# A change to a kernel

A Trainium2 kernel in raw Bass. Each change is traced through the code before it is run; then its result is given, and at the end why.

## The inputs

From the reference program:

~~~python
D_MODEL = 1024
BATCH = 1
SEQ = 128
DEPTH = 1
DEC_BATCH = 1
DEC_SEQ = 256
PAST_LEN = 128
GRID_W = 64
EPS = 1e-6
N_MOD = 6
A_HEADS = 8
A_HEAD_DIM = 64
A_V_DIM = 2 * A_HEAD_DIM
A_QK_W = A_HEADS * 2 * A_HEAD_DIM
A_V_W = A_HEADS * A_V_DIM
Q_BLOCK = 128
ROPE_BASE = 10000.0
S_INNER = 2 * D_MODEL
S_HEADDIM = 64
S_HEADS = S_INNER // S_HEADDIM
S_GROUPS = 4
S_HPG = S_HEADS // S_GROUPS
S_STATE = 128
S_CONV = 3
S_CHUNK = 128
S_CONV_CH = S_INNER + 2 * S_GROUPS * S_STATE
N_EXPERTS = 16
EC_FACTOR = 2
D_FF = 2 * D_MODEL
IN_SIZES = (A_QK_W, A_QK_W, A_V_W, S_INNER, S_CONV_CH, 2 * S_HEADS, 2 * D_MODEL)
IN_SPLIT = tuple(sum(IN_SIZES[:i + 1]) for i in range(len(IN_SIZES) - 1))
IN_WIDTH = sum(IN_SIZES)
kernel_name = 'hybrid_diffattn_ssd_ec_diffusion_step'
~~~

The reference program's inputs, by name, type and shape:

~~~text
x_prompt: float32 [1, 128, 1024]
x_sample: float32 [1, 256, 1024]
cache_k: float32 [1, 1, 128, 8, 128]
cache_v: float32 [1, 1, 128, 8, 128]
state_ssd: float32 [1, 1, 2, 32, 64, 128]
c: float32 [1, 1024]
c_ctx: float32 [1024]
w_ada: float32 [1, 1024, 6144]
b_ada: float32 [1, 6144]
g_pre_mix: float32 [1, 1024]
g_post_mix: float32 [1, 1024]
g_pre_ffn: float32 [1, 1024]
g_post_ffn: float32 [1, 1024]
w_in: float32 [1, 1024, 10304]
lam_q1: float32 [1, 64]
lam_k1: float32 [1, 64]
lam_q2: float32 [1, 64]
lam_k2: float32 [1, 64]
w_subln: float32 [1, 128]
conv_w: float32 [1, 3, 3072]
conv_b: float32 [1, 3072]
dt_bias: float32 [1, 2, 32]
a_log: float32 [1, 2, 32]
d_skip: float32 [1, 32]
w_ssd_norm: float32 [1, 2048]
w_o_attn: float32 [1, 1024, 1024]
w_o_ssd: float32 [1, 2048, 1024]
w_out: float32 [1, 1024, 1024]
w_router: float32 [1, 1024, 16]
w_gate: float32 [1, 16, 1024, 2048]
w_up: float32 [1, 16, 1024, 2048]
w_down: float32 [1, 16, 2048, 1024]
~~~

## The kernel

This version passes the check below. Parts that the changes do not touch are left out, as marked.

~~~python
import math
from contextlib import ExitStack
import numpy as np
import concourse.bass as bass
from concourse import mybir
F32 = mybir.dt.float32
U32 = mybir.dt.uint32
ALU = mybir.AluOpType
ACT = mybir.ActivationFunctionType
AX = mybir.AxisListType
P = 128
NT = 3
NTOK = NT * P
D = 1024
KT = D // P
EPS = 1e-6
CW = 512
A_HEADS, A_HD, A_VD = 8, 64, 128
S_INNER, S_HEADS, S_HD, S_GROUPS, S_STATE = 2048, 32, 64, 4, 128
S_HPG = S_HEADS // S_GROUPS
# ... lines 21 to 24 left out
LAM_INIT = 0.8 - 0.6 * math.exp(-0.3 * 0)
Q0, K0, V0 = 0, 1024, 2048
Z0, X0, B0, C0 = 3072, 5120, 7168, 7680
DT0, GA0, GS0 = 8192, 8256, 9280
# ... lines 29 to 37 stand in the diff
    todo += [("w_in", GS0 + j * CW, 0) for j in range(2)]
    todo += [("w_o_ssd", j * CW, k) for j in range(2) for k in range(2)]
# ... lines 40 to 42 left out
    return todo
MIXER_CHUNKS = mixer_chunks()
# ... lines 45 to 50 stand in the diff
        mixer[n] = by_partition(np.asarray(inputs[name])[0, k * D:(k + 1) * D, c:c + CW])
    gate, up, down = (np.asarray(inputs[n])[0] for n in ("w_gate", "w_up", "w_down"))
# ... lines 53 to 62 left out
def shape_constants():
# ... lines 64 to 68 left out
    half, nf = A_HD // 2, A_HD // 4
# ... lines 70 to 78 left out
    axis = (i % A_HD) // half
    ang = pos[axis] * inv[i % nf][:, None]
    c[:, C_COS:C_COS + 2 * P] = np.cos(ang.astype(np.float32))
# ... lines 82 to 89 stand in the diff
        self.eng, self.sem, self.n = eng, sem, 0
# ... lines 91 to 95 left out
def build(nc, t_in, t_out, consts, scratch):
    ctx = ExitStack()
    with ctx:
# ... lines 99 to 101 left out
        def sem(name):
            if name not in sems:
                sems[name] = ctx.enter_context(nc.semaphore(name))
            return sems[name]
        def at(kib, *shape):
            n = int(np.prod(shape))
            off = int(kib * 256)
            assert off + n <= 53184, (kib, shape)
            v = arena[:, off:off + n]
            if len(shape) == 1:
                return v
            names = "abcd"[:len(shape)]
            return v.rearrange(f"p ({' '.join(names)}) -> p {' '.join(names)}",
                               **{k: s for k, s in zip(names[1:], shape[1:])})
        slots = [at(16 * s, KT, CW) for s in range(FF_SLOTS)]
        cst = at(96, C_END)
        ident, tri_f, tri_b = cst[:, C_ID:C_ID + P], cst[:, C_TF:C_TF + P], cst[:, C_TB:C_TB + P]
# ... lines 119 to 141 stand in the diff
        stat = small(48)
        neg_max, row_max, row_sum, inv_sum = small(2, 2), small(2, 2), small(2, 2), small(2, 2)
# ... lines 144 to 160 stand in the diff
        ytmp = at(84.75, 512)
        junk = at(86.75, 512)
        cbm = at(88.75, 2, 2, P)
        st_out = at(90.75, 2, 512)
        BC = at(134, 8, PAD)
        BTM = at(146.25, NT, 512)
# ... lines 167 to 170 left out
        qT = at(134, A_HEADS, NTOK)
        kT = at(146, A_HEADS, 512)
# ... lines 173 to 182 stand in the diff
        o_sb = at(83, 4, P)
# ... lines 184 to 205 left out
        xeT = at(170, KT, NE, CAP)
# ... lines 207 to 212 stand in the diff
        assert NM % 2 == 0
        AT = {}
# ... lines 215 to 224 left out
        def _(pe):
            n_p, n_x, n_w, n_t = [0], [0], [0], [0]
            AT["chunk_end"] = []
            def p_written():
                pe.wait_ge(sem("p_free"), n_p[0])
            def x_written():
                pe.wait_ge(sem("x_free"), n_x[0])
# ... lines 232 to 235 left out
                    pe.wait_ge(sem("p_free"), n + k - 4)
# ... lines 237 to 239 left out
            def x_bank():
                n = n_x[0]
                n_x[0] += 1
                if n >= 4:
                    pe.wait_ge(sem("x_free"), n - 3)
                return psum[:, 4 + n % 4]
            def x_done(mm):
                mm.then_inc(sem("x_ready"), 1)
# ... lines 248 to 254 stand in the diff
            def cm_tile(w, ct, src=None, last=False):
                src = h1T if src is None else src
# ... lines 257 to 272 left out
            def ada():
                w = chunk()
                b = p_bank()
                for k in range(KT):
                    q = k % 4
                    mm = pe.matmul(b[32 * q:32 * q + 32, :], cond[:, k, :], w[:, k, :], start=k < 4, stop=k >= 4,
                                   tile_position=(0, 32 * q))
                p_done(mm)
                chunk_used()
                ada_at.append(n_p[0])
            def ada_cm(j):
# ... lines 284 to 291 stand in the diff
            AT["ada_x"] = []
            def transposes(pairs):
                b = x_bank()
                at_ = 0
                for src in pairs:
                    rows, width = src.shape[0], int(np.prod(src.shape[1:]))
                    mm = pe.transpose(b[0:width, at_:at_ + rows], src, ident[0:rows, 0:rows])
# ... lines 299 to 318 stand in the diff
                    cm_tile(w, ct, last=ct == 3)
# ... lines 320 to 380 left out
            for u, (g, t) in enumerate(units):
                if t == 0:
# ... lines 383 to 392 stand in the diff
                x_done(mm)
                first, *others = beside(g, t)
                side(first)
                if t == 0:
                    for d in range(2):
# ... lines 398 to 406 stand in the diff
                    for d in range(2):
# ... lines 408 to 424 left out
                x_done(mm)
# ... lines 426 to 436 stand in the diff
            x_written()
# ... lines 438 to 454 left out
            def rope(i):
                pe.wait_ge(sem("p_free"), AT["q"] + i + 1)
# ... lines 457 to 459 left out
            for i in range(2 * A_HEADS):
# ... lines 461 to 463 left out
# ... lines 464 to 477 stand in the diff
                    tm_tile(w, t, last=t == 2)
            AT["v"] = n_p[0]
            pairs = [(h, t) for h in range(A_HEADS) for t in range(NT)]
            NA = len(pairs)
# ... lines 482 to 488 stand in the diff
# ... lines 489 to 524 left out
                    pe.wait_ge(sem("x_free"), aT_at[i - 3])
# ... lines 526 to 554 left out
                pe.wait_ge(sem("x_free"), h2_at[t])
# ... lines 556 to 605 left out
            with pe.Fori(0, NE // GE) as g:
# ... lines 607 to 649 left out
                for n, (t, half) in enumerate([(t, half) for t in range(NT) for half in range(2)]):
# ... lines 651 to 657 left out
# ... lines 658 to 668 stand in the diff
                sp.dma_start(slots[s].rearrange("p k n -> p (k n)"), expert_w[e, c]).then_inc(sem(f"ff_slot{s}"), 16)
            def wait_used(e, c):
                if c >= 8 and c % 2:
                    sp.wait_ge(sem(f"d_ready{(c - 8) // 2}"), e + 1)
                elif c % 2:
                    sp.wait_ge(sem("gu_ready"), e * 4 + (c // 2 + 1))
                else:
                    sp.wait_ge(sem("ff_used"), e * 6 + (c // 2 + 1))
            for c in range(12):
                if c == 0:
                    sp.wait_ge(sem("ssd_over"), 1)
                if c == 2:
                    sp.wait_ge(sem("attn_over"), 1)
                if c == 4:
                    sp.wait_ge(sem("p_ready"), AT["chunk_end"][NM - 1][1])
# ... lines 684 to 690 left out
# ... lines 691 to 703 stand in the diff
                pool.tensor_tensor(out, src, stat[:, 40:41], ALU.pow).then_inc(sem("pow_done"), 1)
            def store(dst, src, waits):
# ... lines 706 to 713 stand in the diff
            def load_cs(n):
                g, t = units[n // 2]
                if n >= 4:
                    pool.wait_ge(sem("x_ready"), AT["y"][n // 2 - 2])
# ... lines 718 to 731 stand in the diff
            def y_power(u):
                power(stat[:, 8 + u % 2:9 + u % 2], stat[:, 10 + u % 2:11 + u % 2], ("yms_ready", u + 1))
            for u, (g, t) in enumerate(units):
# ... lines 735 to 739 left out
                if t == 0:
# ... lines 741 to 757 stand in the diff
            pool.wait_ge(sem("p_ready"), AT["scores"][-1])
            pool.dma_start(x[:, 0, :], t_in["x_prompt"][0]).then_inc(sem("x_again"), 16)
            pool.dma_start(x[:, 1:3, :], t_in["x_sample"][0].rearrange("(t p) d -> p t d", p=P)).then_inc(sem("x_again"), 16)
            pool.wait_ge(sem("attn_over"), 1)
            pool.dma_start(wr, t_in["w_router"][0].rearrange("(k p) n -> p k n", p=P)).then_inc(sem("wr_in"), 16)
# ... lines 763 to 765 left out
            pool.wait_ge(sem("x_ready"), AT["dispatched"])
# ... lines 767 to 775 left out
        def _(act):
# ... lines 777 to 783 left out
            def p_free(ins):
                return ins.then_inc(sem("p_free"), 1)
            def t_write():
# ... lines 787 to 812 stand in the diff
                    act.wait_ge(sem("x_ready"), AT["ada_x"][j - 2])
# ... lines 814 to 819 stand in the diff
# ... lines 820 to 823 left out
                act.wait_ge(sem("p_free"), n_p[0])
                act.activation(cc, r[:, 1:PAD + 1], ACT.Identity, scale=vec_b[:, 24 + ch:25 + ch],
                               bias=vec_b[:, 72 + ch:73 + ch]).then_inc(sem("conv_in"), 1)
# ... lines 827 to 836 left out
                act.wait_ge(sem("p_free"), n)
                t_write()
                act.activation(th, zs2[:, g % 2, t, :], ACT.Tanh).then_inc(sem("t_ready"), 1)
            def items(todo):
                prev = None
                for it in [*todo, None]:
# ... lines 843 to 855 left out
                    if prev:
# ... lines 857 to 865 stand in the diff
            act.wait_ge(sem("dt_abs"), 1)
            act.activation(t_tot, tmp_a, ACT.Exp).then_inc(sem("dt_exp"), 1)
            act.activation(a_neg, a_neg, ACT.Exp).then_inc(sem("a_exp"), 1)
# ... lines 869 to 891 left out
                    act.wait_ge(sem("ssd_over"), 1)
# ... lines 893 to 932 left out
            act.wait_ge(sem("x_free"), AT["oTa"])
# ... lines 934 to 937 left out
                act.wait_ge(sem("p_free"), n_p[0])
                if t == 0:
                    act.wait_ge(sem("attn_over"), 1)
                act.activation(xn[:, t, :], y[:, t, :], ACT.Square, accum_out=stat[:, 32 + t:33 + t]).then_inc(sem("sq_ready"), 1)
                act.wait_ge(sem("xnew_ready"), t + 1)
                act.activation(xn[:, t, :], x[:, t, :], ACT.Square, accum_out=stat[:, 32 + t:33 + t]).then_inc(sem("sq_ready"), 1)
# ... lines 944 to 960 left out
            with act.Fori(0, NE // GE) as g:
                for i in range(GE):
# ... lines 963 to 966 left out
                    for j in range(2):
                        act.wait_ge(sem(f"d_ready{j}"), g * GE + (i + 1))
                        for q in range(2):
                            c0 = j * CW + q * 2 * P
                            for dst, lo in ((stage_s, 0), (stage_p, CAP_S)):
                                cp = act.activation(dst[CAP_S * i:CAP_S * (i + 1), c0:c0 + 2 * P],
                                                    psum[HALF * q + lo:HALF * q + lo + CAP_S, 5 + j, 0:2 * P], ACT.Copy)
                        cp.then_inc(sem(f"d_free{j}"), 1)
# ... lines 975 to 981 stand in the diff
        def _(dve):
            c = Count(dve, sem("dve_step"))
            n_x, n_t, n_c = [0], [0], [0]
            z_at = {}
            def x_take():
                n = n_x[0]
                n_x[0] += 1
                dve.wait_ge(sem("x_ready"), n + 1)
                return psum[:, 4 + n % 4]
            def x_free(ins):
                return ins.then_inc(sem("x_free"), 1)
            def link(ins):
                c.do(ins)
                c.settle()
            def x_settle():
# ... lines 997 to 1050 stand in the diff
            last.then_inc(sem("pads_ready"), 1)
# ... lines 1052 to 1068 left out
            def items(todo):
                prev = None
                for it in [*todo, None]:
# ... lines 1072 to 1080 left out
                        prev[0](*prev[1:])
# ... lines 1082 to 1088 stand in the diff
            dve.tensor_tensor(tmp_a, dt, cs, ALU.min).then_inc(sem("dt_abs"), 1)
            dve.wait_ge(sem("dt_exp"), 1)
            dve.tensor_scalar(cs, t_tot, 1.0, None, ALU.add).then_inc(sem("dt_one"), 1)
# ... lines 1092 to 1116 left out
            dve.wait_ge(sem("x_ready"), n_x[0])
# ... lines 1118 to 1128 left out
            def mean_square(u):
                dve.wait_ge(sem("ysq_ready"), u + 1)
                dve.tensor_scalar(stat[:, 10 + u % 2:11 + u % 2], stat[:, 36 + u % 2:37 + u % 2], 1.0 / 512, EPS,
                                  ALU.mult, ALU.add).then_inc(sem("yms_ready"), 1)
            def rstd_of(u):
                dve.wait_ge(sem("pow_done"), pw[0] + 1)
# ... lines 1135 to 1145 left out
            for u, (g, t) in enumerate(units):
# ... lines 1147 to 1149 left out
                if t == 0:
# ... lines 1151 to 1159 stand in the diff
                    last = dve.tensor_tensor(cbm[:, u % 2, d, :], b[:, 0:P], tri, ALU.mult)
                x_free(last)
                if t < 2:
                    if t == 1:
                        dve.wait_ge(sem("x_ready"), n_x[0])
# ... lines 1165 to 1185 left out
                if t == 0:
                    for d in range(2):
                        b = x_take()
                        if g:
                            dve.wait_ge(sem("stored"), 32 * g)
# ... lines 1191 to 1200 stand in the diff
                if u:
# ... lines 1202 to 1222 left out
            dve.wait_ge(sem("p_free"), AT["gs"])
            x_settle()
            dve.memset(lam_t[:, 6:7], 0.0).then_inc(sem("ssd_over"), 1)
            for i in range(KT):
                dve.wait_ge(sem("p_free"), AT["gs"] + i + 1)
                dve.scalar_tensor_tensor(mergedT[:, i, :], gsT[:, i, :], 1.0, proj_tmp[:, i % 2, :],
                                         ALU.add, ALU.mult).then_inc(sem("merged_ready"), 1)
            for i in range(2 * A_HEADS):
                h = i % A_HEADS
                b = x_take()
                dst = qT[:, h, P:NTOK] if i < A_HEADS else kT[:, h, 2 * P:4 * P]
                c.do(dve.tensor_tensor(dst, rope_raw[:, i % 2, :], cos_t, ALU.mult))
                x_free(dve.tensor_tensor(rope_tmp, b[:, 0:2 * P], sin_t, ALU.mult))
                c.settle()
# ... lines 1237 to 1248 stand in the diff
            for i in range(NA + 5):
# ... lines 1250 to 1258 left out
                    dve.wait_ge(sem("pow_done"), pw[0] + 1)
# ... lines 1260 to 1265 left out
                    dve.wait_ge(sem("p_free"), AT["scores"][j] + 2)
# ... lines 1267 to 1278 left out
                if 3 <= i <= NA + 2:
# ... lines 1280 to 1285 left out
                    dve.tensor_tensor_reduce(out=o_junk, in0=o_sb[:, j % 4, :], in1=o_sb[:, j % 4, :],
                                             scale=1.0 / A_VD, scalar=EPS, op0=ALU.mult, op1=ALU.add,
                                             accum_out=stat[:, 16 + j % 4:17 + j % 4]).then_inc(sem("oms_ready"), 1)
                if i >= 5:
                    j = i - 5
                    h, t = divmod(j, NT)
# ... lines 1292 to 1298 stand in the diff
                dve.wait_ge(sem("p_free"), AT["attn_end"] + i + 1)
                tv = proj_tmp[:, i % 2, :]
                link(dve.scalar_tensor_tensor(tv, gaT[:, i, :], 1.0, tv, ALU.add, ALU.mult))
                dve.tensor_tensor(mergedT[:, i, :], mergedT[:, i, :], tv, ALU.add).then_inc(sem("merged_ready"), 1)
# ... lines 1303 to 1319 left out
            def residual(m, r, signal, done, sq):
                for t in range(NT):
                    dve.wait_ge(sem("sq_ready"), sq + t + 1)
                    dve.tensor_scalar(stat[:, m + t:m + t + 1], stat[:, 32 + t:33 + t], 1.0 / D, EPS, ALU.mult, ALU.add)\
                       .then_inc(sem(signal), 1)
                for t in range(NT):
                    dve.wait_ge(sem("pow_done"), pw[0] + t + 1)
                    link(dve.scalar_tensor_tensor(y[:, t, :], y[:, t, :], stat[:, r + t:r + t + 1],
                                                  Gb[:, min(t, 1), :], ALU.mult, ALU.mult))
                    dve.tensor_tensor(x[:, t, :], x[:, t, :], y[:, t, :], ALU.add).then_inc(sem(done), 1)
                pw[0] += NT
            dve.wait_ge(sem("x_again"), 32)
            def mean_square(dst, src, n, signal):
                dve.wait_ge(sem("sq_ready"), n)
# ... lines 1334 to 1345 stand in the diff
            def tile_to_h2(t):
# ... lines 1347 to 1393 left out
                    dve.wait_ge(sem("x_ready"), n_x[0])
# ... lines 1395 to 1421 left out
            with dve.Fori(0, NE // GE) as g:
# ... lines 1423 to 1440 left out
                for n, (t, half) in enumerate([(t, half) for t in range(NT) for half in range(2)]):
                    dve.wait_ge(sem("comb_ready"), g * 6 + (n + 1))
# ... lines 1443 to 1473 stand in the diff
~~~

## The check

Each version is built for the chip and then run in the instruction-level simulator with its race detector on. The run must end, and the outputs must be finite and agree with the reference within bounds. A version can fail by a data race, a semaphore race, a deadlock, NaN or inf, wrong values, a read of memory that it has not written, or a refusal by the build. The simulator fills memory that was never written with NaN and refuses most reads of bytes that still belong to an earlier tile.

## Change 1, to the kernel above

~~~diff
--- before.py
+++ after.py
@@ -29,9 +29,11 @@
 PAD = NTOK + 1
 TOK = (0, P + 1, 2 * P + 1)
 FF_SLOTS = 6
-C_ID, C_TF, C_TB, C_PM, C_ON, C_COS, C_SIN, C_IO, C_SEL, C_END = 0, 128, 256, 384, 512, 640, 896, 1152, 1154, 1156
+C_ID, C_TF, C_TB, C_PM, C_ON, C_COS, C_SIN, C_IO, C_END = 0, 128, 256, 384, 512, 640, 896, 1152, 1154
+ADA_ORDER = (0, 2, 1, 3, 4, 5, 6, 7, 8, 9, 10, 11)
+V_A, V_B, V_DT, V_AL, V_DS, V_END = 0, 96, 209, 273, 337, 369
 def mixer_chunks():
-    todo = [("w_ada", j * CW, 0) for j in range(4)]
+    todo = [("w_ada", j * CW, 0) for j in ADA_ORDER[:4]]
     todo += [("w_in", B0, 0), ("w_in", C0, 0)]
     for g in range(S_GROUPS):
         todo += [("w_in", X0 + g * CW, 0), ("w_in", Z0 + g * CW, 0)]
@@ -45,6 +47,22 @@
 EC = 12
 def by_partition(block):
     return block.reshape(KT, P, -1).transpose(1, 0, 2).reshape(P, -1)
+def lay_out_small(inputs):
+    def col(name):
+        return np.asarray(inputs[name], np.float32).reshape(-1, P).T
+    def row(name):
+        return np.tile(np.asarray(inputs[name], np.float32).reshape(1, -1), (P, 1))
+    vectors = np.concatenate(
+        [col(n) for n in ("b_ada", "g_pre_mix", "g_post_mix", "g_pre_ffn", "g_post_ffn", "c_ctx", "c",
+                          "conv_w", "conv_b", "w_ssd_norm", "w_subln")]
+        + [row(n) for n in ("dt_bias", "a_log", "d_skip")], axis=1)
+    lam = np.concatenate([row(n) for n in ("lam_q1", "lam_k1", "lam_q2", "lam_k2")], axis=1)
+    x = np.concatenate([np.asarray(inputs["x_prompt"])[0], np.asarray(inputs["x_sample"])[0]])
+    x_cm = x.reshape(NTOK, KT, P).transpose(2, 1, 0).reshape(P, KT * NTOK)
+    h0 = np.asarray(inputs["state_ssd"])[0, 0].reshape(2, S_GROUPS, S_HPG * S_HD, S_STATE).transpose(0, 1, 3, 2)
+    ck = np.asarray(inputs["cache_k"])[0, 0].transpose(2, 1, 0)
+    return {n: np.ascontiguousarray(a) for n, a in
+            (("vectors", vectors), ("lam", lam), ("x_cm", x_cm), ("h0_cm", h0), ("ck_cm", ck))}
 def lay_out_weights(inputs):
     mixer = np.empty((len(MIXER_CHUNKS), P, KT * CW), np.float32)
     for n, (name, c, k) in enumerate(MIXER_CHUNKS):
@@ -82,8 +100,6 @@
     c[:, C_SIN:C_SIN + 2 * P] = np.sin(ang.astype(np.float32))
     c[:, C_IO] = i
     c[:, C_IO + 1] = i + P
-    for j in range(2):
-        c[:, C_SEL + j] = i % 32 == j
     return c
 class Count:
     def __init__(self, eng, sem):
@@ -119,23 +135,21 @@
         perm, ones = cst[:, C_PM:C_PM + P], cst[:, C_ON:C_ON + P]
         cos_t, sin_t = cst[:, C_COS:C_COS + 2 * P], cst[:, C_SIN:C_SIN + 2 * P]
         iota = cst[:, C_IO:C_IO + 2]
-        cond_rows = cst[:, C_SEL:C_SEL + 2]
         sm = [101.0]
         def small(*shape):
             v = at(sm[0], *shape)
             sm[0] += int(np.prod(shape)) / 256
             assert sm[0] <= 109
             return v
-        vec_a = small(96)
-        vec_b = small(113)
+        vecs = small(V_END)
+        vec_a, vec_b = vecs[:, V_A:V_B], vecs[:, V_B:V_DT]
+        dt_bias, a_neg, d_skip = vecs[:, V_DT:V_AL], vecs[:, V_AL:V_DS], vecs[:, V_DS:V_END]
         cond = at(109, KT, 32)
         mod = small(48, 2)
         aff1 = small(2 * KT, 2)
         aff2 = small(2 * KT, 2)
         gpost = small(2 * KT, 2)
         dt_w = at(203.5, KT, 64)
-        dt_bias, a_neg = small(64), small(64)
-        d_skip = small(S_HEADS)
         dt, cs, e_cs, dec_dt = small(NT, 64), small(NT, 64), small(NT, 64), small(NT, 64)
         e_tot, t_tot, tmp_a = small(NT, 64), small(NT, 64), small(NT, 64)
         lam_in, lam_t = at(58, 4, A_HD), small(8)
@@ -144,17 +158,17 @@
         route = small(8)
         h1T = at(110, KT, NTOK)
         mergedT = at(122, KT, NTOK)
-        x0 = at(32, NT, D)
-        rows_a, rows_b = at(44, P), at(44.5, P)
-        junk0, junk1 = at(46, D), at(50, D)
+        x_cm = at(32, KT, NTOK)
+        rdiag = at(44, NT, P)
+        cond_t = at(45.5, 32)
+        x_sq = at(46, KT, NTOK)
         raw2 = at(32, 2, PAD + 2)
         conv2 = at(35.25, 2, PAD)
         th = at(38.5, 512)
         xs = at(40.5, 4, PAD)
         xTM = at(46.75, NT, 512)
         zs2 = at(52.75, 2, NT, 512)
-        h0raw = at(64.75, 2, 4, P)
-        h0T = at(68.75, 2, 512)
+        h0T = at(64.75, 2, 2, 512)
         hT1 = at(72.75, 2, 512)
         xdec = at(76.75, 2, 512)
         y1 = at(80.75, 2, 512)
@@ -173,10 +187,8 @@
         vT = at(162, 4, D)
         oTa = at(178, A_HEADS, NTOK)
         gaT = at(190, KT, NTOK)
-        k_out = at(202, D)
         rope_raw = at(64, 2, 2 * P)
         rope_tmp = at(66, 2 * P)
-        ck_raw = at(67, D)
         prob = at(71, 2, 2, NTOK)
         amix = at(77, 2, NTOK)
         aT = at(80, 2, NTOK)
@@ -207,6 +219,7 @@
         Gb = at(199, 2, D)
         diag = at(194.5, 2, 4, P)
         mod_rows = at(89.25, 2, CW)
+        ada_slots = (slots[0], slots[1], slots[4], at(134, KT, CW))
         last_junk = at(32, D)
         mixer_w, expert_w, dt_cols = t_in["mixer_chunks"], t_in["expert_chunks"], t_in["dt_columns"]
         NM = len(MIXER_CHUNKS)
@@ -248,7 +261,10 @@
             def chunk():
                 n = n_w[0]
                 n_w[0] += 1
-                pe.wait_ge(sem(f"w_in_slot{n % 2}"), 16 * (n // 2 + 1))
+                if n in (2, 3):
+                    pe.wait_ge(sem(f"ada_in{n}"), 16)
+                    return ada_slots[n]
+                pe.wait_ge(sem(f"w_in_slot{n % 2}"), 16 * ((n - 2 if n > 3 else n) // 2 + 1))
                 return slots[n % 2]
             def chunk_used():
                 AT["chunk_end"].append(("p_ready", n_p[0]))
@@ -284,8 +300,7 @@
                 pe.wait_ge(sem("p_free"), ada_at[j])
                 b = x_bank()
                 for ct in range(4):
-                    mm = pe.matmul(b[:, 2 * ct:2 * ct + 2], mod_rows[:, j % 2, ct * P:(ct + 1) * P], cond_rows,
-                                   start=True, stop=True)
+                    mm = pe.transpose(b[:, ct * P:(ct + 1) * P], mod_rows[:, j % 2, ct * P:(ct + 1) * P], ident)
                 x_done(mm)
                 AT["ada_x"].append(n_x[0])
             ada_at = []
@@ -299,20 +314,26 @@
                     at_ += rows
                 x_done(mm)
             pe.wait_ge(sem("const_in"), 16)
-            pe.wait_ge(sem("rows_a_in"), 16 * 7)
-            transposes([rows_a[0:96, :]])
-            pe.wait_ge(sem("rows_b_in"), 16 * 4)
-            transposes([rows_b[0:113, :]])
+            pe.wait_ge(sem("x_sq_ready"), 1)
+            b = x_bank()
+            for t in range(NT):
+                for k in range(KT):
+                    mm = pe.matmul(b[:, t:t + 1], x_sq[:, k, t * P:(t + 1) * P], ones[:, 0:1],
+                                   start=k == 0, stop=k == KT - 1)
+            x_done(mm)
             pe.wait_ge(sem("cond_ready"), 1)
-            for j in range(4):
+            ada()
+            pe.wait_ge(sem("rdiag_ready"), NT)
+            b = x_bank()
+            for t in range(NT):
+                mm = pe.matmul(b[:, t * P:(t + 1) * P], ones, rdiag[:, t, :], start=True, stop=True)
+            x_done(mm)
+            for j in range(1, 4):
                 ada()
-                if j:
-                    ada_cm(j - 1)
+                ada_cm(j - 1)
             ada_cm(3)
-            pe.wait_ge(sem("xn_ready"), NT)
-            for k in range(KT):
-                transposes([x0[:, t, k * P:(k + 1) * P] for t in range(NT)])
-            x_written()
+            pe.wait_ge(sem("h1_dve"), 4 + 4)
+            pe.wait_ge(sem("h1_act"), 4)
             for _ in range(2):
                 w = chunk()
                 for ct in range(4):
@@ -383,10 +404,6 @@
                     pe.wait_ge(sem("t_used"), x_items[g])
                     for tt in range(NT):
                         transposes([xs[:, c, TOK[tt]:TOK[tt] + P] for c in range(4)])
-                    for d in range(2):
-                        pe.wait_ge(sem(f"h0_in_d{d}"), 16 * (g + 1))
-                        transposes([h0raw[:, d, c, :] for c in range(4)])
-                    AT.setdefault("h0", []).append(n_x[0])
                 b = x_bank()
                 mm = pe.matmul(b[:, 0:P], BC[:, g, TOK[t]:TOK[t] + P], BC[:, 4 + g, TOK[t]:TOK[t] + P],
                                start=True, stop=True)
@@ -398,9 +415,7 @@
                         pe.wait_ge(sem("xdec_ready"), 4 * g + d + 1)
                         pe.wait_ge(sem("x_free"), btm_at)
                         b = x_bank()
-                        for c in range(4):
-                            mm = pe.matmul(b[:, c * P:(c + 1) * P], xdec[:, d, c * P:(c + 1) * P],
-                                           BTM[:, 0, g * P:(g + 1) * P], start=True, stop=True)
+                        mm = pe.matmul(b[:, :], BTM[:, 0, g * P:(g + 1) * P], xdec[:, d, :], start=True, stop=True)
                         x_done(mm)
                         AT.setdefault("st", []).append(n_x[0])
                 if t == 1:
@@ -426,11 +441,13 @@
                 if t:
                     if t == 1:
                         pe.wait_ge(sem("x_free"), hT1_at)
+                        for d in range(2):
+                            pe.wait_ge(sem(f"h0_in_d{d}_{g % 2}"), 16 * (g // 2 + 1))
                     for d in range(2):
                         fresh = (t == 1) == (d == 0)
                         b = x_bank()
                         mm = pe.matmul(b[:, :], BC[:, 4 + g, TOK[t]:TOK[t] + P],
-                                       h0T[:, d, :] if fresh else hT1[:, d, :], start=True, stop=True)
+                                       h0T[:, g % 2, d, :] if fresh else hT1[:, d, :], start=True, stop=True)
                         x_done(mm)
             back_to_cm(len(units) - 1)
             AT["gs"] = n_p[0]
@@ -464,14 +481,6 @@
                 if i:
                     rope(i - 1)
             rope(2 * A_HEADS - 1)
-            pe.wait_ge(sem("ck_in"), 16)
-            for j in range(2):
-                transposes([ck_raw[:, (4 * j + c) * P:(4 * j + c + 1) * P] for c in range(4)])
-            AT["ck"] = n_x[0]
-            p_written()
-            for j in range(2):
-                transposes([kT[:, 4 * j + c, 0:P] for c in range(4)])
-                AT.setdefault("kout", []).append(n_x[0])
             for _ in range(2):
                 w = chunk()
                 for t in range(NT):
@@ -482,7 +491,7 @@
             assert n_p[0] % 2 == 0
             AT["attn"] = n_p[0]
             pe.wait_ge(sem("rope_done"), 2 * A_HEADS)
-            pe.wait_ge(sem("x_free"), AT["ck"])
+            pe.wait_ge(sem("ck_in"), 16)
             pe.wait_ge(sem("p_free"), AT["v"])
             aT_at = []
             pe.wait_ge(sem("cv_in"), 16)
@@ -658,11 +667,14 @@
                     mm.then_inc(sem("comb_ready"), 1)
         @block.sync
         def _(sp):
-            sp.dma_start(cst, consts).then_inc(sem("const_in"), 16)
-            for n in range(NM):
-                if n >= 2:
-                    name, value = AT["chunk_end"][n - 2]
-                    sp.wait_ge(sem(name), value)
+            sp.dma_start(vecs, t_in["vectors"]).then_inc(sem("vec_in"), 16)
+            sp.dma_start(x_cm.rearrange("p k n -> p (k n)"), t_in["x_cm"]).then_inc(sem("x_in"), 16)
+            for n in range(4):
+                sp.dma_start(ada_slots[n].rearrange("p k n -> p (k n)"), mixer_w[n])\
+                  .then_inc(sem(f"ada_in{n}" if n >= 2 else f"w_in_slot{n}"), 16)
+            for n in range(4, NM):
+                name, value = AT["chunk_end"][n - 4 if n < 6 else n - 2]
+                sp.wait_ge(sem(name), value)
                 sp.dma_start(slots[n % 2].rearrange("p k n -> p (k n)"), mixer_w[n]).then_inc(sem(f"w_in_slot{n % 2}"), 16)
             def load(e, c):
                 s = (c + 2) % FF_SLOTS
@@ -691,13 +703,9 @@
         n_store = [0]
         @block.gpsimd
         def _(pool):
-            pool.dma_start(dt_bias, t_in["dt_bias"][0].rearrange("a h -> (a h)").partition_broadcast(P)).then_inc(sem("dtp_in"), 16)
-            pool.dma_start(a_neg, t_in["a_log"][0].rearrange("a h -> (a h)").partition_broadcast(P)).then_inc(sem("dtp_in"), 16)
-            pool.dma_start(d_skip, t_in["d_skip"][0].partition_broadcast(P)).then_inc(sem("dtp_in"), 16)
-            for i, name in enumerate(("lam_q1", "lam_k1", "lam_q2", "lam_k2")):
-                pool.dma_start(lam_in[:, i, :], t_in[name][0].partition_broadcast(P)).then_inc(sem("lam_in"), 16)
+            pool.dma_start(lam_in.rearrange("p a d -> p (a d)"), t_in["lam"]).then_inc(sem("lam_in"), 16)
             pool.dma_start(dt_w.rearrange("p k n -> p (k n)"), dt_cols).then_inc(sem("dtw_in"), 16)
-            pool.memset(stat[:, 40:41], -0.5).then_inc(sem("pool_const"), 1)
+            pool.memset(stat[:, 40:43], -0.5).then_inc(sem("pool_const"), 1)
             pool.wait_ge(sem("pool_const"), 1)
             def power(out, src, waits):
                 pool.wait_ge(sem(waits[0]), waits[1])
@@ -706,8 +714,8 @@
                 pool.wait_ge(sem(waits[0]), waits[1])
                 n_store[0] += 1
                 pool.dma_start(dst, src).then_inc(sem("stored"), 16)
-            for t in range(NT):
-                power(stat[:, t:t + 1], stat[:, 4 + t:5 + t], ("ms_ready", t + 1))
+            pool.wait_ge(sem("ms_ready"), 1)
+            pool.tensor_tensor(stat[:, 0:3], stat[:, 4:7], stat[:, 40:43], ALU.pow).then_inc(sem("rstd_ready"), 1)
             pool.wait_ge(sem("x_free"), AT["csT"])
             pool.dma_start(scratch.rearrange("d t h l -> h d t l"), csT[0:32]).then_inc(sem("csT_out"), 16)
             pool.wait_ge(sem("csT_out"), 16)
@@ -718,14 +726,9 @@
                 pool.dma_start(ebuf[:, n % 4].rearrange("p h l -> p (h l)"),
                                scratch[n % 2, t, S_HPG * g:S_HPG * (g + 1), :].rearrange("h l -> (h l)")
                                .partition_broadcast(P)).then_inc(sem(f"cs_in{n % 4}"), 16)
-            state = t_in["state_ssd"][0, 0]
-            new_state = t_out["state"][0, 0]
             def load_h0(g):
-                if g:
-                    pool.wait_ge(sem("x_ready"), AT["h0"][g - 1])
                 for d in range(2):
-                    pool.dma_start(h0raw[:, d], state[d, S_HPG * g:S_HPG * (g + 1)].rearrange(
-                        "(c a) p n -> (a p) c n", a=2)).then_inc(sem(f"h0_in_d{d}"), 16)
+                    pool.dma_start(h0T[:, g % 2, d, :], t_in["h0_cm"][d, g]).then_inc(sem(f"h0_in_d{d}_{g % 2}"), 16)
             load_h0(0)
             for n in range(4):
                 load_cs(n)
@@ -741,17 +744,15 @@
                     if g + 1 < S_GROUPS:
                         load_h0(g + 1)
                     for d in range(2):
-                        store(new_state[d, S_HPG * g:S_HPG * (g + 1)].rearrange("(c a) p n -> (a p) c n", a=2),
-                              st_out[:, d].rearrange("p (c n) -> p c n", n=P), ("x_free", AT["st"][2 * g + d]))
+                        store(t_out["state"][d, g], st_out[:, d], ("x_free", AT["st"][2 * g + d]))
                 if u + 2 < len(units):
                     load_cs(2 * u + 4)
                     load_cs(2 * u + 5)
             y_power(len(units) - 1)
-            pool.wait_ge(sem("ssd_over"), 1)
-            pool.dma_start(ck_raw, t_in["cache_k"][0, 0].rearrange("s h d -> s (h d)")).then_inc(sem("ck_in"), 16)
             pool.wait_ge(sem("p_ready"), AT["q"] + 1)
+            pool.dma_start(kT[:, :, P:2 * P], t_in["ck_cm"]).then_inc(sem("ck_in"), 16)
             pool.dma_start(vT[:, 1, :], t_in["cache_v"][0, 0].rearrange("s h d -> s (h d)")).then_inc(sem("cv_in"), 16)
-            store(t_out["k"][0, 0].rearrange("s h d -> s (h d)"), k_out, ("x_free", AT["kout"][1]))
+            store(t_out["k"], kT[:, :, 0:P], ("p_free", AT["q"] + 2 * A_HEADS))
             store(t_out["v"][0, 0].rearrange("s h d -> s (h d)"), vT[:, 0, :], ("p_free", AT["v"]))
             for i in range(A_HEADS * NT):
                 power(stat[:, 12 + i % 4:13 + i % 4], stat[:, 16 + i % 4:17 + i % 4], ("oms_ready", i + 1))
@@ -787,26 +788,12 @@
                 if n_t[0]:
                     act.wait_ge(sem("t_used"), n_t[0])
                 n_t[0] += 1
-            def rows(dst, at_, src, n, s):
-                act.dma_start(dst[at_:at_ + n, :], src.rearrange("(a p) -> a p", p=P)).then_inc(sem(s), 16)
-            rows(rows_a, 80, t_in["c_ctx"], 8, "rows_a_in")
-            rows(rows_a, 88, t_in["c"][0], 8, "rows_a_in")
-            rows(rows_a, 0, t_in["b_ada"][0], 48, "rows_a_in")
-            for i, name in enumerate(("g_pre_mix", "g_post_mix", "g_pre_ffn", "g_post_ffn")):
-                rows(rows_a, 48 + 8 * i, t_in[name][0], 8, "rows_a_in")
-            act.dma_start(x0[:, 0, :], t_in["x_prompt"][0]).then_inc(sem("x_in"), 16)
-            act.dma_start(x0[:, 1:3, :], t_in["x_sample"][0].rearrange("(t p) d -> p t d", p=P)).then_inc(sem("x_in"), 16)
-            rows(rows_b, 0, t_in["conv_w"][0].rearrange("k c -> (k c)"), 72, "rows_b_in")
-            rows(rows_b, 72, t_in["conv_b"][0], 24, "rows_b_in")
-            rows(rows_b, 96, t_in["w_ssd_norm"][0], 16, "rows_b_in")
-            rows(rows_b, 112, t_in["w_subln"][0], 1, "rows_b_in")
-            act.wait_ge(sem("x_free"), 1)
-            act.activation(junk1[:, 0:16], vec_a[:, 80:96], ACT.Tanh, scale=0.5).then_inc(sem("cond_t"), 1)
-            act.wait_ge(sem("x_in"), 32)
-            for t in range(NT):
-                if t:
-                    act.wait_ge(sem("sq_ready"), t)
-                act.activation(junk0, x0[:, t, :], ACT.Square, accum_out=stat[:, 32 + t:33 + t]).then_inc(sem("sq_ready"), 1)
+            act.dma_start(cst, consts).then_inc(sem("const_in"), 16)
+            act.wait_ge(sem("vec_in"), 16)
+            act.activation(cond_t[:, 0:16], vec_a[:, 80:96], ACT.Tanh, scale=0.5).then_inc(sem("cond_t"), 1)
+            act.wait_ge(sem("x_in"), 16)
+            act.activation(x_sq.rearrange("p k n -> p (k n)"), x_cm.rearrange("p k n -> p (k n)"), ACT.Square)\
+               .then_inc(sem("x_sq_ready"), 1)
             def ada(j):
                 b = p_take()
                 if j >= 2:
@@ -814,6 +801,10 @@
                 p_free(act.activation(mod_rows[:, j % 2, :], b[:, :], ACT.Copy))
             for j in range(4):
                 ada(j)
+            act.wait_ge(sem("aff1_ready"), 2)
+            for k in range(4, KT):
+                act.activation(h1T[:, k, 0:P], x_cm[:, k, 0:P], ACT.Identity, scale=aff1[:, k, 0:1],
+                               bias=aff1[:, KT + k, 0:1]).then_inc(sem("h1_act"), 1)
             def conv_in(i, ch):
                 b = p_take()
                 r, cc = raw2[:, i % 2], conv2[:, i % 2]
@@ -857,9 +848,8 @@
                         prev[0](*prev[1:])
                     prev = nxt
             act.wait_ge(sem("pads_ready"), 1)
-            act.wait_ge(sem("x_free"), 2)
+            act.wait_ge(sem("vec_ready"), 1)
             items([("x", 4 + j, c_) for j in range(2) for c_ in range(4)])
-            act.wait_ge(sem("dtp_in"), 48)
             for lo, n in ((0, 1), (1, 2)):
                 b = p_take()
                 p_free(act.activation(dt[:, lo:lo + n, :], b[:, 0:64 * n].rearrange("p (t h) -> p t h", h=64), ACT.Copy))
@@ -975,7 +965,7 @@
             for t in range(NT):
                 act.wait_ge(sem("comb_done"), 6 * (NE // GE - 1) + 2 * (t + 2))
                 if t:
-                    act.wait_ge(sem("sq_ready"), 9 + t)
+                    act.wait_ge(sem("sq_ready"), 6 + t)
                 act.activation(last_junk, y[:, t, :], ACT.Square,
                                accum_out=stat[:, 32 + t:33 + t]).then_inc(sem("sq_ready"), 1)
         @block.vector
@@ -997,54 +987,55 @@
                 dve.wait_ge(sem("x_free"), n_x[0])
             def wide(v, n):
                 return v.unsqueeze(2).broadcast_to([v.shape[0], v.shape[1], n])
+            dve.wait_ge(sem("vec_in"), 16)
+            link(dve.tensor_scalar(cond_t[:, 16:32], vec_a[:, 80:96], 0.5, None, ALU.mult))
+            dve.memset(cond[:, :, 2:32], 0.0)
+            dve.wait_ge(sem("cond_t"), 1)
+            dve.scalar_tensor_tensor(cond[:, :, 0:2].rearrange("p k c -> p c k"), cond_t[:, 0:16].rearrange("p (c k) -> p c k", c=2),
+                                     1.0, cond_t[:, 16:32].rearrange("p (c k) -> p c k", c=2), ALU.add, ALU.mult)\
+               .then_inc(sem("cond_ready"), 1)
+            dve.tensor_scalar(vec_b[:, 112:113], vec_b[:, 112:113], 1.0 - LAM_INIT, None, ALU.mult)
+            dve.tensor_scalar(vec_b[:, 0:96], vec_b[:, 0:96], 0.5, None, ALU.mult).then_inc(sem("vec_ready"), 1)
             b = x_take()
-            x_free(dve.tensor_copy(vec_a, b[:, 0:96]))
+            x_free(dve.tensor_scalar(stat[:, 4:7], b[:, 0:3], 1.0 / D, EPS, ALU.mult, ALU.add))
+            x_settle()
+            dve.memset(lam_t[:, 7:8], 0.0).then_inc(sem("ms_ready"), 1)
+            dve.wait_ge(sem("const_in"), 16)
+            dve.wait_ge(sem("rstd_ready"), 1)
+            for t in range(NT):
+                dve.tensor_scalar(rdiag[:, t, :], ident, stat[:, t:t + 1], None, ALU.mult).then_inc(sem("rdiag_ready"), 1)
             b = x_take()
-            dve.tensor_scalar(vec_b[:, 0:96], b[:, 0:96], 0.5, None, ALU.mult)
-            dve.tensor_scalar(vec_b[:, 112:113], b[:, 112:113], 1.0 - LAM_INIT, None, ALU.mult)
-            x_free(dve.tensor_copy(vec_b[:, 96:112], b[:, 96:112]))
+            x_free(dve.tensor_tensor(x_cm, x_cm, b[:, 0:NTOK].unsqueeze(1).broadcast_to([P, KT, NTOK]), ALU.mult))
             x_settle()
-            dve.wait_ge(sem("cond_t"), 1)
-            dve.memset(cond[:, :, 2:32], 0.0)
-            link(dve.tensor_scalar(junk1[:, 16:32], vec_a[:, 80:96], 0.5, None, ALU.mult))
-            dve.scalar_tensor_tensor(cond[:, :, 0:2].rearrange("p k c -> p c k"), junk1[:, 0:16].rearrange("p (c k) -> p c k", c=2),
-                                     1.0, junk1[:, 16:32].rearrange("p (c k) -> p c k", c=2), ALU.add, ALU.mult)\
-               .then_inc(sem("cond_ready"), 1)
-            def normalise(out_of, src_of, m, r, signal, done, sq):
-                for t in range(NT):
-                    dve.wait_ge(sem("sq_ready"), sq + t + 1)
-                    dve.tensor_scalar(stat[:, m + t:m + t + 1], stat[:, 32 + t:33 + t], 1.0 / D, EPS, ALU.mult, ALU.add)\
-                       .then_inc(sem(signal), 1)
-                for t in range(NT):
-                    dve.wait_ge(sem("pow_done"), pw[0] + t + 1)
-                    dve.tensor_scalar(out_of(t), src_of(t), stat[:, r + t:r + t + 1], None, ALU.mult)\
-                       .then_inc(sem(done), 1)
-                pw[0] += NT
             pw = [0]
-            normalise(lambda t: x0[:, t, :], lambda t: x0[:, t, :], 4, 0, "ms_ready", "xn_ready", 0)
-            dve.wait_ge(sem("lam_in"), 64)
+            dve.wait_ge(sem("lam_in"), 16)
             link(dve.tensor_tensor(lam_in[:, 0:4:2, :], lam_in[:, 0:4:2, :], lam_in[:, 1:4:2, :], ALU.mult))
             dve.tensor_reduce(lam_t[:, 0:2], lam_in[:, 0:4:2, :], AX.X, ALU.add).then_inc(sem("lam_dot"), 1)
-            def ada_cm(j):
+            def ada_cm(s):
+                j = ADA_ORDER[s]
+                m4 = mod[:, 4 * j:4 * j + 4, :]
                 b = x_take()
-                x_free(dve.tensor_tensor(mod[:, 4 * j:4 * j + 4, :], b[:, 0:8].rearrange("p (a c) -> p a c", c=2),
-                                         wide(vec_a[:, 4 * j:4 * j + 4], 2), ALU.add))
-            def affine(dst, sc, sh, gain):
-                dve.scalar_tensor_tensor(dst[:, 0:KT, :], mod[:, sc:sc + KT, :], 1.0, wide(vec_a[:, gain:gain + KT], 2),
-                                         ALU.add, ALU.mult)
-                link(dve.tensor_copy(dst[:, KT:2 * KT, :], mod[:, sh:sh + KT, :]))
-            for j in range(4):
-                ada_cm(j)
-            x_settle()
-            affine(aff1, 8, 0, 48)
-            dve.memset(lam_t[:, 7:8], 0.0)
-            def to_cm(dst, aff):
-                for k in range(KT):
-                    b = x_take()
-                    dve.tensor_scalar(dst[:, k, 0:P], b[:, 0:P], aff[:, k, 0:1], aff[:, KT + k, 0:1], ALU.mult, ALU.add)
-                    x_free(dve.tensor_scalar(dst[:, k, P:NTOK], b[:, P:NTOK], aff[:, k, 1:2], aff[:, KT + k, 1:2],
-                                             ALU.mult, ALU.add))
-            to_cm(h1T, aff1)
+                parts = b[:, :].rearrange("p (a q r) -> p a r q", a=4, q=4)[:, :, 0:2, :]
+                x_free(dve.tensor_reduce(m4, parts, AX.X, ALU.add))
+                x_settle()
+                link(dve.tensor_tensor(m4, m4, wide(vec_a[:, 4 * j:4 * j + 4], 2), ALU.add))
+            def affine(dst, sc, sh, gain, lo=0, n=KT):
+                dve.scalar_tensor_tensor(dst[:, lo:lo + n, :], mod[:, sc + lo:sc + lo + n, :], 1.0,
+                                         wide(vec_a[:, gain + lo:gain + lo + n], 2), ALU.add, ALU.mult)
+                return dve.tensor_copy(dst[:, KT + lo:KT + lo + n, :], mod[:, sh + lo:sh + lo + n, :])
+            for half in range(2):
+                ada_cm(2 * half)
+                ada_cm(2 * half + 1)
+                affine(aff1, 8, 0, 48, 4 * half, 4).then_inc(sem("aff1_ready"), 1)
+                dve.wait_ge(sem("aff1_ready"), half + 1)
+                for k in range(4 * half, 4 * half + 4):
+                    if not half:
+                        dve.tensor_scalar(h1T[:, k, 0:P], x_cm[:, k, 0:P], aff1[:, k, 0:1], aff1[:, KT + k, 0:1],
+                                          ALU.mult, ALU.add)
+                    dve.tensor_scalar(h1T[:, k, P:NTOK], x_cm[:, k, P:NTOK], aff1[:, k, 1:2], aff1[:, KT + k, 1:2],
+                                      ALU.mult, ALU.add).then_inc(sem("h1_dve"), 1)
+            dve.wait_ge(sem("h1_act"), 4)
+            dve.wait_ge(sem("h1_dve"), KT)
             dve.wait_ge(sem("x_ready"), n_x[0])
             for col in (0, P + 1, PAD + 1):
                 last = dve.memset(raw2[:, :, col:col + 1], 0.0)
@@ -1082,7 +1073,6 @@
                     prev = nxt
             items([("x", 4 + j, c_) for j in range(2) for c_ in range(4)])
             dve.wait_ge(sem("p_free"), AT["dt"])
-            dve.wait_ge(sem("dtp_in"), 48)
             bias3 = dt_bias.unsqueeze(1).broadcast_to([P, NT, 64])
             link(dve.tensor_tensor(dt, dt, bias3, ALU.add))
             link(dve.tensor_scalar(cs, dt, -1.0, None, ALU.mult))
@@ -1151,9 +1141,6 @@
                     for tt in range(NT):
                         b = x_take()
                         x_free(dve.tensor_copy(xTM[:, tt, :], b[:, :]))
-                    for d in range(2):
-                        b = x_take()
-                        x_free(dve.tensor_copy(h0T[:, d, :], b[:, :]))
                     x_settle()
                 b = x_take()
                 for d, tri in ((0, tri_f), (1, tri_b)):
@@ -1191,10 +1178,11 @@
                         x_free(dve.tensor_copy(st_out[:, d, :], b[:, :]))
                 if t == 1:
                     for d in range(2):
+                        dve.wait_ge(sem(f"h0_in_d{d}_{g % 2}"), 16 * (g // 2 + 1))
                         b = x_take()
                         tt = 1 + d
                         link(dve.tensor_tensor(hT1[:, d].rearrange("p (h e) -> p h e", e=S_HD),
-                                               h0T[:, d].rearrange("p (h e) -> p h e", e=S_HD),
+                                               h0T[:, g % 2, d].rearrange("p (h e) -> p h e", e=S_HD),
                                                wide(e_tot[:, tt, 32 * d + 8 * g:32 * d + 8 * g + 8], S_HD), ALU.mult))
                         x_free(dve.tensor_tensor(hT1[:, d], hT1[:, d], b[:, :], ALU.add))
                 items(beside(g, t))
@@ -1237,12 +1225,6 @@
                 x_settle()
                 dve.tensor_tensor(dst, dst, rope_tmp, ALU.add).then_inc(sem("rope_done"), 1)
                 dve.wait_ge(sem("rope_done"), i + 1)
-            for j in range(2):
-                b = x_take()
-                x_free(dve.tensor_copy(kT[:, 4 * j:4 * j + 4, P:2 * P], b[:, :].rearrange("p (h s) -> p h s", s=P)))
-            for j in range(2):
-                b = x_take()
-                x_free(dve.tensor_copy(k_out[:, j * 512:(j + 1) * 512], b[:, :]))
             NA = A_HEADS * NT
             keys = lambda i: P if i % NT == 0 else NTOK
             late = []
@@ -1292,7 +1274,7 @@
                     b = x_take()
                     x_free(dve.tensor_scalar(oTa[:, h, t * P:(t + 1) * P], b[:, 0:P], vec_b[:, 112:113], None, ALU.mult))
             x_settle()
-            affine(aff2, 32, 24, 64)
+            link(affine(aff2, 32, 24, 64))
             dve.tensor_tensor(gpost[:, 0:KT, :], mod[:, 16:24, :], wide(vec_a[:, 56:64], 2), ALU.mult)
             link(dve.tensor_tensor(gpost[:, KT:2 * KT, :], mod[:, 40:48, :], wide(vec_a[:, 72:80], 2), ALU.mult))
             for i in range(KT):
@@ -1334,12 +1316,12 @@
                 dve.tensor_scalar(dst, src, 1.0 / D, EPS, ALU.mult, ALU.add).then_inc(sem(signal), 1)
             def tile_norm(t):
                 s0 = stat[:, 32 + t:33 + t]
-                mean_square(stat[:, 24 + t:25 + t], s0, 3 + 2 * t + 1, "ms2_ready")
+                mean_square(stat[:, 24 + t:25 + t], s0, 2 * t + 1, "ms2_ready")
                 dve.wait_ge(sem("pow_done"), pw[0] + 1)
                 link(dve.scalar_tensor_tensor(y[:, t, :], y[:, t, :], stat[:, 20 + t:21 + t],
                                               Gb[:, min(t, 1), :], ALU.mult, ALU.mult))
                 dve.tensor_tensor(x[:, t, :], x[:, t, :], y[:, t, :], ALU.add).then_inc(sem("xnew_ready"), 1)
-                mean_square(stat[:, 4 + t:5 + t], s0, 3 + 2 * t + 2, "ms3_ready")
+                mean_square(stat[:, 4 + t:5 + t], s0, 2 * t + 2, "ms3_ready")
                 dve.wait_ge(sem("pow_done"), pw[0] + 2)
                 dve.tensor_scalar(xn[:, t, :], x[:, t, :], stat[:, t:t + 1], None, ALU.mult).then_inc(sem("xn2_ready"), 1)
                 pw[0] += 2
@@ -1443,31 +1425,33 @@
                     acc = y[:, t, half * CW:(half + 1) * CW]
                     dve.tensor_tensor(acc, acc, psum[:, (7, 4)[n % 2], :], ALU.add).then_inc(sem("comb_done"), 1)
             dve.wait_ge(sem("comb_done"), 2 + 6 * (NE // GE))
-            residual(24, 20, "ms4_ready", "out_ready", 9)
+            residual(24, 20, "ms4_ready", "out_ready", 6)
     return nc
 def kernel(**inputs):
     import numpy as _np
     import concourse.bacc as _bacc
     from concourse import mybir as _mybir
     from concourse.bass_utils import run_bass_kernel_spmd as _run
-    names = ["x_prompt", "x_sample", "cache_k", "cache_v", "state_ssd", "c", "c_ctx", "b_ada",
-             "g_pre_mix", "g_post_mix", "g_pre_ffn", "g_post_ffn", "lam_q1", "lam_k1", "lam_q2", "lam_k2",
-             "w_subln", "conv_w", "conv_b", "dt_bias", "a_log", "d_skip", "w_ssd_norm", "w_router"]
+    names = ["x_prompt", "x_sample", "cache_v", "w_router"]
     nc = _bacc.Bacc("TRN2", target_bir_lowering=False, num_devices=1)
     arrays, t_in, t_out = {}, {}, {}
     f32 = _mybir.dt.float32
     given = {name: _np.ascontiguousarray(inputs[name]) for name in names}
     given.update(lay_out_weights(inputs))
+    given.update(lay_out_small(inputs))
     for name, a in given.items():
         arrays["in_" + name] = a
         t_in[name] = nc.dram_tensor("in_" + name, a.shape, f32, kind="ExternalInput").ap()
     arrays["shape_consts"] = shape_constants()
     consts = nc.dram_tensor("shape_consts", (P, C_END), f32, kind="ExternalInput").ap()
-    outs = {"xp": (1, P, D), "xs": (1, 2 * P, D), "k": (1, 1, P, A_HEADS, 2 * A_HD),
-            "v": (1, 1, P, A_HEADS, A_VD), "state": (1, 1, 2, S_HEADS, S_HD, S_STATE)}
+    outs = {"xp": (1, P, D), "xs": (1, 2 * P, D), "k": (2 * A_HD, A_HEADS, P),
+            "v": (1, 1, P, A_HEADS, A_VD), "state": (2, S_GROUPS, S_STATE, S_HPG * S_HD)}
     for name, shape in outs.items():
         t_out[name] = nc.dram_tensor("out_" + name, shape, f32, kind="ExternalOutput").ap()
     scratch = nc.dram_tensor("cs_rows", (2, NT, S_HEADS, P), f32, kind="Internal").ap()
     build(nc, t_in, t_out, consts, scratch)
     r = _run(nc, [arrays], core_ids=[0])
-    return tuple(r.results[0]["out_" + name] for name in outs)
+    got = {name: r.results[0]["out_" + name] for name in outs}
+    got["k"] = _np.ascontiguousarray(got["k"].transpose(2, 1, 0))[None, None]
+    got["state"] = _np.ascontiguousarray(got["state"].transpose(0, 1, 3, 2)).reshape(1, 1, 2, S_HEADS, S_HD, S_STATE)
+    return tuple(got[name] for name in outs)
~~~

### Trace

1. Hunks in order.
- Constants: C_SEL is dropped; ADA_ORDER and the V_* offsets are added.
- Host side: `lay_out_small` builds vectors, lam, x_cm, h0_cm and ck_cm. Outputs k and state change shape and are transposed back.
- Buffers: vecs, x_cm, rdiag, cond_t, x_sq, a double h0T, ada_slots. h0raw, k_out and ck_raw go.
- PE: chunk slots, ada_cm by transpose, a sum of squares by matmul, a broadcast of rstd, the h1 waits. The h0, ck and k transposes are dropped, and the state matmul is turned around.
- SP: a new load order.
- Pool: one pow over three columns; h0, ck, k and state DMAs.
- ACT: square of x_cm, half of the prompt's h1T.
- DVE: new prologue, `affine` in halves, sq_ready offsets lowered by 3.

2. Space. `vecs` takes 96+113+64+64+32 = 369 floats, the sum of the five old tiles, so `small` is unchanged. x_cm is 8·384·4 = 12 KiB, 32..44; rdiag 44..45.5; cond_t fits below 46; x_sq 46..58; lam_in starts at 58. h0T is 2·2·512·4 = 8 KiB, 64.75..72.75, where hT1 begins. cst ends at 96+4.51 KiB, below 101. None of these overlaps the next.

3. Host layout. `vectors` has 48+8·4+8+8 = 96 columns, then 72+24+16+1 = 113, then 160. c_ctx is at 80 and c at 88, as the old rows were. h0 becomes [d,g,n,(h p)], 128×512. The old transposed column was c·128+a·64+p, which is h·64+p: the same. New state output is BTM^T·xdec = [n, 512]; the host swaps the last axes and reshapes. k is [d,h,s], turned to [s,h,d]. Shapes agree.

4. Chunk slots. SP loads n=0,1 to slots 0,1 and n=2,3 to slots[4] (64..80) and 134..150 with their own semaphores. n=4 waits chunk_end[0], n=5 chunk_end[1], n=6 chunk_end[4]. PE for n=4 waits 16·(2//2+1)=32 on w_in_slot0, which has had increments from 0 and 4. n=6 waits 48. Correct. Could load_h0(0) hit slots[4] while it is in use? Pool first waits `x_free` at AT["csT"], far after chunk 2. BC at 134 is written only from B/C projections, which PE issues after ada 3.

5. ADA order. Slot s=0,1 carries j=0 and 2: shift 0..3, scale 8..11. `affine(aff1, 8, 0, 48, 0, 4)` reads exactly these; half 1 reads mod 4..7 and 12..15, from j=1 and 3. From s=4 on the order is the identity.

6. ada_cm. The transpose puts row 32q+c at column 32q+c. `"p (a q r) -> p a r q"` sliced to r 0:2 gives [P,4,2,4], reduced over q to [P,4,2]. Rows of all four quadrants were written by ada, and cond columns 2..31 are zero, so no NaN. Four transposes in one bank accumulate nothing, so clearing bits does no harm. One PSUM input on DVE. Legal.

7. Norm statistics. lhsT x_sq[ch, tok] times ones gives [tok, 1]; each t group finishes k=0..7 before the next start clears the bits, data stays. DVE writes stat 4:7, `x_settle` waits x_free 1, a later memset raises ms_ready; Pool then pows with stat 40:43, memset to -0.5 and awaited by pool_const. rstd_ready gates rdiag; ones^T·rdiag[t] gives rstd_n on every row. x_cm is multiplied in place; the ACT read for x_sq finished before x_sq_ready, PE and x_ready, so it is ordered. The constant's fill value is in lines left out; the name and the new use say ones.

8. Deadlock? DVE raises cond_ready before its first x_take. PE: const_in, x_sq_ready, bank 0, cond_ready, ada 0, rdiag_ready 3, bank 1. Pool needs ms_ready only. ACT ada(2) waits ada_x[0], which PE issues after ada 1. ada_cm(2) is x bank n=4 and waits x_free 1, ada_cm(3) 2. No cycle.

9. h1T. DVE increments h1_dve once per k, total 8; ACT four times for prompt columns of k 4..7 after aff1_ready 2. PE waits 8 and 4. raw2 overlaps x_cm; the memsets follow `dve.wait_ge(sem("h1_act"), 4)` and h1_dve 8, and ACT writes raw2 after pads_ready. DVE reads aff1 after waiting on its own aff1_ready. Closed.

10. Removed waits. dtp_in becomes vec_in, which both ACT and DVE wait for before a_neg, dt_bias and d_skip. ACT's vec_b reads follow vec_ready, the later of the two DVE scalings. DVE const use follows const_in. lam_in needs 16 for one DMA.

11. h0T reuse. load_h0(2) overwrites buffer 0 at u=3. Last readers are DVE hT1 at (0,1) and PE at (0,2), d=1, since (t==1)==(d==0) holds there too. The tail call `y_power(len(units) - 1)` suggests that iteration 3 calls y_power(2) first, waiting yms_ready 3, after DVE consumed that bank; that line is left out. Per-parity semaphores reach 16 then 32, and wait 16 precedes the second increment.

12. x bank phase. Removed banks: prologue 14 to 6 is 8, h0 2·4 = 8, ck and k 4. The sum is 20, a multiple of 4, so fixed banks in later loops keep their phase. The sq_ready shift is consistent: 2t+1, 2t+2, then 6; pw starts at 0 because the first pow uses rstd_ready.

13. kT. The ck DMA now writes kT[:,:,P:2P] at p_ready q+1, without the ssd_over wait. PE at q+1 has p_free at least q-3, and those ACT copies into the two-deep proj_tmp depend on merged_ready, itself after ssd_over. BTM's readers are PE matmuls, done. PE waits ck_in before attention. What else lies in 152..162 is left out; vT at 162 already had this gate.

14. k store. It now reads kT[:,:,0:P] by DMA after p_free q+16, when the last ACT copy is done. Does anything order the end of this read before the reuse of 146..162 after attention? The v store from vT has the same need, and a wait on `stored` that covers it would cover k too, being a count over all stores. Those lines are left out, as are the later tiles' addresses; this stays the open risk.

15. Weighing. Layouts, counts, semaphore values and bank phase all work out. The riskiest access is the DMA read of kT for the k output against a later writer; its start is closed by `("p_free", AT["q"] + 2 * A_HEADS)`, its end only by unseen lines. The early ck write comes second. The forecast is a pass, a data race on kT being the likeliest failure.

Verdict before the run: it passes the check (chance of passing: 75 in 100).

### Result

The version passed the check. It also gave the right result on a Trainium2 chip.

## Why change 1 passed

A near version deadlocked:

~~~text
DeadlockException: Deadlock detected!
simulate(): machine quiescent with 41 timeline(s) still parked — deadlock:
  core 0 I-2088: parked on SemWait { wait: SyncWait { sync_type: semaphore, id: 132, ant_name: Some("xn2_ready"), wait_mode: sem_ge_imm, wait_value: Some(1), wait_reg: None }, receive_overhead_ns: 12 }
  core 0 I-3372: parked on SemWait { wait: SyncWait { sync_type: semaphore, id: 105, ant_name: Some("p_ready"), wait_mode: sem_ge_imm, wait_value: Some(158), wait_reg: None }, receive_overhead_ns: 0 }
[cut]
~~~

From that version to this one:

~~~diff
--- before.py
+++ after.py
@@ -966,5 +966,5 @@
                 act.wait_ge(sem("comb_done"), 6 * (NE // GE - 1) + 2 * (t + 2))
                 if t:
-                    act.wait_ge(sem("sq_ready"), 9 + t)
+                    act.wait_ge(sem("sq_ready"), 6 + t)
                 act.activation(last_junk, y[:, t, :], ACT.Square,
                                accum_out=stat[:, 32 + t:33 + t]).then_inc(sem("sq_ready"), 1)
@@ -1317,10 +1317,10 @@
             def tile_norm(t):
                 s0 = stat[:, 32 + t:33 + t]
-                mean_square(stat[:, 24 + t:25 + t], s0, 3 + 2 * t + 1, "ms2_ready")
+                mean_square(stat[:, 24 + t:25 + t], s0, 2 * t + 1, "ms2_ready")
                 dve.wait_ge(sem("pow_done"), pw[0] + 1)
                 link(dve.scalar_tensor_tensor(y[:, t, :], y[:, t, :], stat[:, 20 + t:21 + t],
                                               Gb[:, min(t, 1), :], ALU.mult, ALU.mult))
                 dve.tensor_tensor(x[:, t, :], x[:, t, :], y[:, t, :], ALU.add).then_inc(sem("xnew_ready"), 1)
-                mean_square(stat[:, 4 + t:5 + t], s0, 3 + 2 * t + 2, "ms3_ready")
+                mean_square(stat[:, 4 + t:5 + t], s0, 2 * t + 2, "ms3_ready")
                 dve.wait_ge(sem("pow_done"), pw[0] + 2)
                 dve.tensor_scalar(xn[:, t, :], x[:, t, :], stat[:, t:t + 1], None, ALU.mult).then_inc(sem("xn2_ready"), 1)
@@ -1426,5 +1426,5 @@
                     dve.tensor_tensor(acc, acc, psum[:, (7, 4)[n % 2], :], ALU.add).then_inc(sem("comb_done"), 1)
             dve.wait_ge(sem("comb_done"), 2 + 6 * (NE // GE))
-            residual(24, 20, "ms4_ready", "out_ready", 9)
+            residual(24, 20, "ms4_ready", "out_ready", 6)
     return nc
 def kernel(**inputs):
~~~

The change removes the prologue loop whose `act.activation(junk0, x0[:, t, :], ACT.Square, ...)` raised `sq_ready` three times. Every later absolute wait on that semaphore must therefore drop by 3. In `tile_norm`, ACT raises it to 1 after squaring `y`, then stops at `act.wait_ge(sem("xnew_ready"), t + 1)`. DVE raises `xnew_ready` only after `mean_square(stat[:, 24 + t:25 + t], s0, 2 * t + 1, "ms2_ready")`, which asks for exactly 1.

The near version kept `3 + 2 * t + 1`, so it asked for 4 at t=0 while the count stood at 1. ACT and DVE wait on each other, and `xn2_ready` never reaches 1. That is the wait of I-2088 in the message. I-3372, on `p_ready` 158, is likely further downstream.

The other two edited places would also have stopped (not run). After six increments, ACT at t=0 adds a seventh without waiting, and at t=1 it adds the eighth only after its wait, so `9 + t` = 10 is unreachable. `residual(..., 9)` would ask for 10 to 12 of a total of 9. With 6, ACT waits 7 and 8, and DVE waits 7, 8 and 9.

The rule comes from the code's counting waits, and the message confirms it.

The trace in hindsight. The forecast was right. Step 12 decided it: "2t+1, 2t+2, then 6", with `pw` at 0. It gave this one clause, without stating the cycle through `xnew_ready`. Recounting gives 14 − 6 = 8 prologue banks, 8 for h0 and 4 for ck and k, so 20. Step 7 (fill of `ones`), step 11 (order of `y_power(2)`), step 13 (the `proj_tmp` dependence) and step 14 (reuse after the k store) rested on left-out lines. The pass settles for this run the doubts of steps 13 and 14 about `kT`; the race detector found nothing and the chip result was right. The passing version shows no second fault.

To carry over. When a change removes increments of a semaphore that is waited on by absolute counts, recount every later wait on it, on every engine. Then check whether the first stale threshold sits in a handshake where the producer waits for the consumer.
